# A change to a kernel

A Trainium2 kernel in Tile. Each change is traced through the code before it is run; then its result is given, and at the end why.

## The inputs

From the reference program:

~~~python
D_MODEL = 1024
BATCH = 1
SEQ = 1024
DEPTH = 2
CHUNK = 64
RMS_EPS = 1e-6
M_HEADS = 4
M_HEAD_DIM = D_MODEL // 4
M_WIDTH = M_HEADS * M_HEAD_DIM
CONV_K = 4
P_GROUPS = 4
P_WINDOWS = (2, 4, 8, 16)
P_GROUP_DIM = D_MODEL // 4
P_WIDTH = P_GROUPS * P_GROUP_DIM
A_IN = 3 * M_WIDTH + 2 * M_HEADS + 2 * P_WIDTH
A_OUT_IN = M_WIDTH + P_WIDTH
C_HEADS = 8
QK_NOPE = 128
QK_ROPE = 64
QK_HEAD = QK_NOPE + QK_ROPE
V_HEAD = 128
Q_LORA = 384
KV_LORA = 256
C_WIDTH = C_HEADS * V_HEAD
C_IN = Q_LORA + KV_LORA + QK_ROPE + C_WIDTH
ROPE_THETA = 10000.0
Q_BLOCK = 128
N_A = (DEPTH + 1) // 2
N_C = DEPTH // 2
kernel_name = 'hybrid_mlstm_pool_mla_stream'
_drawn_inputs = setup_inputs
def setup_inputs(seed: int = 0) -> dict:
    key = jax.random.key(seed)
    ks = list(jax.random.split(key, 32))
    f32 = jnp.float32
    def normal(shape, scale):
        return jax.random.normal(ks.pop(), shape, f32) * scale
    def gain(shape):
        return 1.0 + normal(shape, 0.02)
    x = normal((BATCH, SEQ, D_MODEL), 1.0)
    offsets = jax.random.randint(ks.pop(), (BATCH, 1), 0, 64) * CHUNK
    positions = (offsets + jnp.arange(SEQ)[None, :]).astype(jnp.int32)
    a_b_if = jnp.concatenate([normal((N_A, M_HEADS), 0.1),
                              jnp.linspace(3.0, 6.0, M_HEADS)[None, :] + normal((N_A, M_HEADS), 0.1)], axis=-1)
    return {
        'x': x,
        'positions': positions,
        'a_norm_g': gain((N_A, D_MODEL)),
        'a_w_in': normal((N_A, D_MODEL, A_IN), D_MODEL ** -0.5),
        'a_b_if': a_b_if,
        'a_conv_w': normal((N_A, CONV_K, M_WIDTH), CONV_K ** -0.5),
        'a_conv_b': normal((N_A, M_WIDTH), 0.02),
        'a_w_q': normal((N_A, M_HEADS, M_HEAD_DIM, M_HEAD_DIM), M_HEAD_DIM ** -0.5),
        'a_w_k': normal((N_A, M_HEADS, M_HEAD_DIM, M_HEAD_DIM), M_HEAD_DIM ** -0.5),
        'a_w_v': normal((N_A, M_HEADS, M_HEAD_DIM, M_HEAD_DIM), M_HEAD_DIM ** -0.5),
        'a_head_norm_g': gain((N_A, M_WIDTH)),
        'a_skip': gain((N_A, M_WIDTH)),
        'a_pool_w': normal((N_A, P_GROUPS, P_GROUP_DIM, P_GROUP_DIM), P_GROUP_DIM ** -0.5),
        'a_pool_scale': 1.0 + normal((N_A, P_WIDTH), 0.1),
        'a_w_out': normal((N_A, A_OUT_IN, D_MODEL), A_OUT_IN ** -0.5),
        'c_norm_g': gain((N_C, D_MODEL)),
        'c_w_in': normal((N_C, D_MODEL, C_IN), D_MODEL ** -0.5),
        'c_q_norm_g': gain((N_C, Q_LORA)),
        'c_kv_norm_g': gain((N_C, KV_LORA)),
        'c_w_uq': normal((N_C, Q_LORA, C_HEADS * QK_HEAD), Q_LORA ** -0.5),
        'c_w_ukv': normal((N_C, KV_LORA, C_HEADS * (QK_NOPE + V_HEAD)), KV_LORA ** -0.5),
        'c_qn_g': gain((N_C, QK_HEAD)),
        'c_kn_g': gain((N_C, QK_HEAD)),
        'c_w_out': normal((N_C, C_WIDTH, D_MODEL), C_WIDTH ** -0.5),
    }
def setup_inputs(seed=0):
    import zlib
    import numpy as np
    out = dict(_drawn_inputs(seed))
    spreads = {}
    factors = {'a_norm_g': 3.109,
     'a_conv_b': 4.9,
     'a_head_norm_g': 8.0,
     'a_skip': 8.0,
     'c_norm_g': 8.0,
     'c_q_norm_g': 8.0,
     'c_kv_norm_g': 8.0,
     'c_qn_g': 8.0,
     'c_kn_g': 8.0}
    for name, (base, spread) in spreads.items():
        noise = np.random.default_rng([zlib.crc32(name.encode()), seed]).standard_normal(out[name].shape)
        drawn = base * np.exp(spread * noise) if base else spread * noise
        out[name] = __import__('jax').numpy.asarray(drawn.astype(out[name].dtype))
    for name, factor in factors.items():
        out[name] = (out[name] * factor).astype(out[name].dtype)
    return out
~~~

## The kernel

This version passes the check below. Parts that the changes do not touch are left out, as marked.

~~~python
import numpy as np
from contextlib import ExitStack
import concourse.bacc as bacc
import concourse.bass as bass
import concourse.tile as tile
from concourse import mybir
from concourse.bass_utils import run_bass_kernel_spmd
from concourse.masks import make_identity
F32 = mybir.dt.float32
F32R = mybir.dt.float32r
I32 = mybir.dt.int32
AF = mybir.ActivationFunctionType
ALU = mybir.AluOpType
PSUM = bass.MemoryType.PSUM
DRAM = bass.MemoryType.DRAM
AX = mybir.AxisListType
P = 128
S = 1024
D = 1024
NT = S // P
KD = D // P
HALF = 512
EPS = 1e-6
M_HEADS = 4
HD = 256
WINDOWS = (2, 4, 8, 16)
C_HEADS = 8
NOPE = 128
ROPE = 64
QKH = NOPE + ROPE
QL = 384
KVL = 256
QL_T = QL // P
KVL_T = KVL // P
A_XM, A_OM, A_GATE, A_ZM, A_XP, A_ZP = 0, 1024, 2048, 2056, 3080, 4104
C_CQ, C_CKV, C_KPE, C_Z = 0, QL, QL + KVL, QL + KVL + ROPE
# ... lines 37 to 45 stand in the diff
    from fractions import Fraction
    out = []
    rest = value
    top = 0
    while Fraction(2) ** (top + 1) <= rest:
        top += 1
    lsb = top - bits + 1
    for _ in range(n):
        unit = Fraction(2) ** lsb
        q = int(rest / unit)
        out.append(float(q * unit))
        rest -= q * unit
        lsb -= bits
    return out
def _two_pi():
    from fractions import Fraction
    digits = "6.28318530717958647692528676655900576839433879875021164194988918461563281"
    whole, frac = digits.split(".")
    return Fraction(int(whole + frac), 10 ** len(frac))
def hybrid(tc, ins, consts, out, dbg=None):
    nc = tc.nc
    ctx = ExitStack()
    with ctx:
        _hybrid(ctx, tc, nc, ins, consts, out, dbg)
def _hybrid(ctx, tc, nc, ins, consts, out, dbg):
    V, A, G, T, SY = nc.vector, nc.scalar, nc.gpsimd, nc.tensor, nc.sync
    x_in = ins["x"][0]
    out_d = out[0]
    def pool(name, bufs=1, **kw):
        return tc.tile_pool(name=name, bufs=bufs, reuse_waits="tile", **kw)
    cp = ctx.enter_context(tc.tile_pool(name="const", bufs=1))
    dp = ctx.enter_context(tc.tile_pool(name="dram", bufs=1, space=DRAM))
    pmm = ctx.enter_context(tc.tile_pool(name="pmm", bufs=5, space=PSUM))
    ptr = ctx.enter_context(tc.tile_pool(name="ptr", bufs=3, space=PSUM))
    y_d = dp.tile([2 * D, S], F32, name="y_d")
    x1_d = dp.tile([S, D], F32, name="x1_d")
    rr_d = dp.tile([M_HEADS, 2, TRI[4]], F32, name="rr_d")
    z_d = dp.tile([D, S], F32, name="z_d")
    oz_d = dp.tile([D, S], F32, name="oz_d")
    rk_d = dp.tile([C_HEADS, S], F32, name="rk_d")
    ident = cp.tile([P, P], F32, name="ident")
    make_identity(nc, ident)
    identr = cp.tile([P, P], F32R, name="identr")
    V.tensor_copy(identr[:], ident[:])
# ... lines 90 to 92 left out
    pieces = []
    def add_rows(name, ap, n):
        nonlocal at
        pieces.append((at, n, ap))
        col[name] = at
        at += n
    add_rows("conv_w", ins["a_conv_w"][0].rearrange("c (k p) -> (c k) p", p=P), 32)
    add_rows("conv_b", ins["a_conv_b"].rearrange("o (k p) -> (o k) p", p=P), 8)
    add_rows("head_g", ins["a_head_norm_g"].rearrange("o (k p) -> (o k) p", p=P), 8)
    add_rows("skip", ins["a_skip"].rearrange("o (k p) -> (o k) p", p=P), 8)
    add_rows("pool_s", ins["a_pool_scale"].rearrange("o (k p) -> (o k) p", p=P), 8)
    add_rows("c_norm_g", ins["c_norm_g"].rearrange("o (k p) -> (o k) p", p=P), 8)
    add_rows("q_norm_g", ins["c_q_norm_g"].rearrange("o (k p) -> (o k) p", p=P), QL_T)
    add_rows("kv_norm_g", ins["c_kv_norm_g"].rearrange("o (k p) -> (o k) p", p=P), KVL_T)
    add_rows("qn_g", ins["c_qn_g"][:, 0:NOPE], 1)
    add_rows("kn_g", ins["c_kn_g"][:, 0:NOPE], 1)
    cols = cp.tile([P, P], F32, name="cols")
    def load_columns():
        G.memset(rows[:], 0.0)
        for r0, n, ap in pieces:
            SY.dma_start(rows[r0:r0 + n, :], ap)
# ... lines 114 to 116 left out
    def gcol(name, i=0):
        c = col[name] + i
        return cols[:, c:c + 1]
    def split(hi, lo, src, hi_eng="pool"):
        if hi_eng == "pool":
            i = G.tensor_scalar(hi, src, 1.0, 1.0, ALU.mult, ALU.mult)
        elif hi_eng == "act":
            i = A.copy(hi, src)
        else:
            i = V.tensor_copy(hi, src)
        return i, V.tensor_tensor(lo, src, hi.bitcast(F32), ALU.subtract)
    def split_scaled(hi, lo, src, scale):
        A.activation(hi, src, AF.Copy if isinstance(scale, float) else AF.Identity, scale=scale)
        V.scalar_tensor_tensor(lo, src, scale, hi.bitcast(F32), ALU.mult, ALU.subtract)
    def split_psum(hi, lo, src):
        A.copy(hi, src)
        V.tensor_tensor(lo, src, hi.bitcast(F32), ALU.subtract)
    def mm3(acc, terms, start=True, stop=True):
        n = len(terms)
        for i, ((lh, ll), (rh, rl)) in enumerate(terms):
            T.matmul(acc, lh, rh, start=start and i == 0, stop=False)
            T.matmul(acc, lh, rl, start=False, stop=False)
            T.matmul(acc, ll, rh, start=False, stop=stop and i == n - 1)
    wpool = {}
    def wload(shape, src, hi_eng="pool", own=None, into=None):
        n = int(np.prod(shape[1:]))
        queue = wpool.get("queue", SY)
        wp, WN, nst, nsp = wpool["now"] if own is None else own
        sp_, nst = wpool.get("stage", (wp, nst)) if own is None else (wp, nst)
        st = sp_.tile([P, WN], F32, name="w_st", tag="w_st", bufs=nst)
        if into is not None:
            flat = "p k n -> p (k n)"
            queue.dma_start(st[:, :n].rearrange("p (k n) -> p k n", n=shape[2]), src)
            split(into[0][:].rearrange(flat), into[1][:].rearrange(flat), st[:, :n], hi_eng)
            return into
        hi = wp.tile([P, WN], F32R, name="w_hi", tag="w_hi", bufs=nsp)
        lo = wp.tile([P, WN], F32R, name="w_lo", tag="w_lo", bufs=nsp)
        if len(shape) == 3:
            sv = st[:, :n].rearrange("p (k n) -> p k n", n=shape[2])
            hv = hi[:, :n].rearrange("p (k n) -> p k n", n=shape[2])
            lv = lo[:, :n].rearrange("p (k n) -> p k n", n=shape[2])
        else:
            sv, hv, lv = st[:, :n], hi[:, :n], lo[:, :n]
        queue.dma_start(sv, src)
        insts = split(hi[:, :n], lo[:, :n], st[:, :n], hi_eng)
        if wpool.pop("behind", None):
            for i in insts:
                tc.keep_in_program_order(i)
        return hv, lv
    def rstd_of(dst, ssq, n):
        V.tensor_scalar(dst, ssq, 1.0 / n, EPS, ALU.mult, ALU.add)
        shape = list(dst.shape)
        G.tensor_tensor(dst, dst, mhalf[:shape[0], 0:1].to_broadcast(shape), ALU.pow)
# ... lines 170 to 188 left out
    def om_weights(h):
        width = HD + (8 if h == M_HEADS - 1 else 0)
        c0 = A_OM + h * HD
        res = []
        for kk in range(2):
            wh, wl = wload([P, 4, width], w_in[kk * 512:(kk + 1) * 512, c0:c0 + width].rearrange("(k p) n -> p k n", p=P))
# ... lines 195 to 199 left out
        ps = pmm.tile([P, 512], F32, name="om_ps", tag="mm")
# ... lines 201 to 207 left out
    with pool("xload") as tp:
# ... lines 209 to 217 left out
        ws = om_weights(M_HEADS - 1)
# ... lines 219 to 226 left out
        def x_norm(j):
            xt = xts[j]
            rs = tp.tile([P, 1], F32, name="x_rs", tag="x_rs", bufs=4)
            sq = tp.tile([P, D], F32, name="x_sq", tag="x_sq", bufs=1)
# ... lines 231 to 233 left out
        def x_turn(j):
            xt = xts[j]
            js = slice(j * P, (j + 1) * P)
# ... lines 237 to 255 left out
    def feat_pieces(c0, use, w=None):
        wh, wl = w or feat_w(c0)
        for half in range(2):
# ... lines 259 to 263 left out
    def run(gen, n=10 ** 6):
        for _ in range(n):
            if next(gen, gen) is gen:
                return
# ... lines 268 to 324 left out
        for half in range(2):
# ... lines 326 to 331 left out
    def zm_pieces(h, xcs, ws=(None, None)):
# ... lines 333 to 363 left out
        ps = ptr.tile([P, 512], F32, name="g_ps", tag="tr")
# ... lines 365 to 429 left out
    class Chunk:
# ... lines 431 to 440 left out
        def v(self, xhl, wv):
            xh, xl = xhl
            vh = hb.tile([P, 4, HD + 2], F32R, name="vh", tag="vh", bufs=1)
            vl = hb.tile([P, 4, HD + 2], F32R, name="vl", tag="vl", bufs=1)
            V.tensor_copy(vh[:, :, HD:HD + 2], vones[:].unsqueeze(1).broadcast_to([P, 4, 2]))
            V.tensor_copy(vl[:, :, HD:HD + 2], vzero[:].unsqueeze(1).broadcast_to([P, 4, 2]))
            for jj in range(2):
                ps = pmm.tile([P, 512], F32, name="v_ps", tag="mm")
                for j2 in range(2):
                    js = slice((2 * jj + j2) * P, (2 * jj + j2 + 1) * P)
                    mm3(ps[:, j2 * HD:(j2 + 1) * HD],
                        [((xh[:, k, js], xl[:, k, js]), (wv[0][:, k, :], wv[1][:, k, :])) for k in range(2)])
                pv = ps[:].rearrange("p (j d) -> p j d", d=HD)
                split_psum(vh[:, 2 * jj:2 * jj + 2, 0:HD], vl[:, 2 * jj:2 * jj + 2, 0:HD], pv)
            self.vh, self.vl = vh, vl
        def kq(self, chl, wk, wq):
            ch, cl = chl
# ... lines 458 to 475 left out
        def decay(self):
            h, c, rb = self.h, self.c, self.rb
            for i in range(4):
                tr = slice(TRI[i], TRI[i + 1])
# ... lines 480 to 482 left out
        def scores(self):
# ... lines 484 to 486 left out
            for i in range(4):
                n = HALF - i * P
                ks = slice(i * P, (i + 1) * P)
                tr = slice(TRI[i], TRI[i + 1])
# ... lines 491 to 494 left out
        def update(self):
            h, kf, vh, vl = self.h, self.kf, self.vh, self.vl
# ... lines 497 to 515 left out
        def outputs(self, sig):
            h, c, sh, sl_, vh, vl, qh, ql = self.h, self.c, self.sh, self.sl, self.vh, self.vl, self.qh, self.ql
            self.hs = hs = hb.tile([P, 4, HD], F32, name="hs", tag="hs", bufs=1)
            ssq = hb.tile([P, 4], F32, name="h_ssq", tag="h_ssq", bufs=2)
            for j in range(4):
# ... lines 521 to 528 left out
                if self.state is not None:
                    sth, stl = self.state
                    pi = pmm.tile([P, 512], F32, name="i_ps", tag="mm")
                    js = slice(j * P, (j + 1) * P)
# ... lines 533 to 542 left out
                sq = hb.tile([P, HD], F32, name="h_sq", tag="h_sq", bufs=1)
# ... lines 544 to 560 left out
    for h in reversed(range(M_HEADS)):
# ... lines 562 to 573 left out
        else:
            sig = new_sig()
            ws = om_weights(h)
# ... lines 577 to 618 left out
    w_out = ins["a_w_out"][0]
    octx = ExitStack()
# ... lines 621 to 637 left out
    wo = [load_wo(0, 0)]
# ... lines 639 to 649 left out
    def norm_stats(tp, srcs):
        ssq = tp.tile([P, 4], F32, name="nt_ssq", tag="nt_ssq", bufs=2)
        for j, xt in enumerate(srcs):
            sq = tp.tile([P, D], F32, name="nt_sq", tag="nt_sq", bufs=1)
# ... lines 654 to 658 left out
    def norm_turn(srcs, gname, hi_of, lo_of):
        for k in range(KD):
# ... lines 661 to 663 left out
            split_scaled(hi_of(k), lo_of(k), ps[:], gcol(gname, k))
    halves = []
    def x1_turn(half):
        hs_ = slice(half * HALF, (half + 1) * HALF)
        norm_turn([t[:] for t in halves[half]], "c_norm_g", lambda k: x1h[:, k, hs_], lambda k: x1l[:, k, hs_])
    for half in range(2):
        if half == 1:
            sctx.close()
            del wpool["stage"]
            x1p = x1n_ctx.enter_context(pool("x1n"))
            x1h = x1p.tile([P, KD, S], F32R, name="x1h")
            x1l = x1p.tile([P, KD, S], F32R, name="x1l")
        x1t = []
        halves.append(x1t)
        for ch in range(2):
            cs = slice(ch * HALF, (ch + 1) * HALF)
            pss = []
            for j in range(4):
                ps = pmm.tile([P, 512], F32, name="o_ps", tag="mm")
                pss.append(ps)
            for n in range(8):
# ... lines 685 to 687 left out
                wh, wl = wo.pop(0) if wo else load_wo(n, ch)
                if ch == 0 and n >= 4:
                    j = 4 * half + n - 4
                    xt = op.tile([P, D], F32, name="x1t", tag="x1t", bufs=8)
                    SY.dma_start(xt[:], x_in[j * P:(j + 1) * P, :])
                    x1t.append(xt)
                for j in range(4):
                    js = slice(j * P, (j + 1) * P)
                    mm3(pss[j][:], [((yh[:, k, js], yl[:, k, js]), (wh[:, k, :], wl[:, k, :])) for k in range(2)],
                        start=n == 0, stop=n == 7)
                if half == 0 and ch == 1:
                    load_y(1, n)
            for j in range(4):
                V.tensor_tensor(x1t[j][:, cs], pss[j][:], x1t[j][:, cs], ALU.add)
            if half == 1 and ch == 0:
                x1_turn(0)
        for j in range(4):
            rowsl = slice((4 * half + j) * P, (4 * half + j + 1) * P)
            SY.dma_start(x1_d[rowsl, :], x1t[j][:])
            if dbg and "x1" in dbg:
                SY.dma_start(dbg["x1"][rowsl, :], x1t[j][:])
        norm_stats(op, [t[:] for t in x1t])
    yctx.close()
    w_c = ins["c_w_in"][0]
    CW = C_Z // 2
    cctx = ExitStack()
    cin = cctx.enter_context(pool("cin"))
    u = cin.tile([P, NT, C_Z], F32, name="u", bufs=1)
    def u_weights(c0):
        ws = []
        for k0 in range(0, KD, 3):
            kn = min(3, KD - k0)
            wh, wl = wload([P, kn, CW], w_c[k0 * P:(k0 + kn) * P, c0:c0 + CW].rearrange("(k p) n -> p k n", p=P))
            ws += [(wh[:, k, :], wl[:, k, :]) for k in range(kn)]
        return ws
    def u_tiles(c0, ws, js):
        for j in js:
            sl = slice(j * P, (j + 1) * P)
            ps = pmm.tile([P, 512], F32, name="u_ps", tag="mm")
            mm3(ps[:, 0:CW], [((x1h[:, k, sl], x1l[:, k, sl]), ws[k]) for k in range(KD)])
            A.copy(u[:, j, c0:c0 + CW], ps[:, 0:CW])
    ws = u_weights(0)
    u_tiles(0, ws, range(0, 4))
# ... lines 731 to 742 stand in the diff
    RH = ROPE // 2
    def rope(rp, src, cg, sg, n, eng):
        shape = [P, n, ROPE]
        ra = rp.tile(shape, F32, name="rope_a", tag=f"rope_a{n}", bufs=1 if n == NT else 2)
        rb = rp.tile(shape, F32, name="rope_b", tag=f"rope_b{n}", bufs=1 if n == NT else 2)
        eng.tensor_tensor(ra[:], src, cg, ALU.mult)
        eng.tensor_tensor(rb[:], src, sg, ALU.mult)
        eng.tensor_tensor(ra[:, :, 0:RH], ra[:, :, 0:RH], rb[:, :, RH:ROPE], ALU.subtract)
        eng.tensor_tensor(ra[:, :, RH:ROPE], ra[:, :, RH:ROPE], rb[:, :, 0:RH], ALU.add)
        return ra
    def rope_tables(rp, cgk, sgk):
        posi = rp.tile([NT, P], I32, name="posi")
        SY.dma_start(posi[:], ins["positions"].rearrange("o (j p) -> (o j) p", p=P))
        posf = rp.tile([NT, P], F32, name="posf")
        V.tensor_copy(posf[:], posi[:])
        pp = ptr.tile([P, 512], F32, name="pos_ps", tag="tr")
        T.transpose(pp[:, 0:NT], posf[:], ident[0:NT, 0:NT])
# ... lines 760 to 762 left out
        SY.dma_start(freq[:], consts["inv_freq"].to_broadcast([P, RH]))
        gains = rp.tile([P, 2, ROPE], F32, name="gains")
        SY.dma_start(gains[:, 0, :], ins["c_qn_g"][:, NOPE:QKH].to_broadcast([P, ROPE]))
        SY.dma_start(gains[:, 1, :], ins["c_kn_g"][:, NOPE:QKH].to_broadcast([P, ROPE]))
        sh3 = [P, NT, RH]
        ang = rp.tile(sh3, F32, name="ang")
        V.tensor_tensor(ang[:], post[:].unsqueeze(2).broadcast_to(sh3), freq[:].unsqueeze(1).broadcast_to(sh3), ALU.mult)
# ... lines 770 to 776 left out
        V.tensor_scalar(k1[:], ang[:], float(1 / (4096 * two_pi)), magic, ALU.mult, ALU.add)
        V.tensor_scalar(k1[:], k1[:], magic, None, ALU.subtract)
        def sub(k, part):
            V.scalar_tensor_tensor(r[:], k[:], -part, r[:], ALU.mult, ALU.add)
        V.scalar_tensor_tensor(r[:], k1[:], -big[0], ang[:], ALU.mult, ALU.add)
        sub(k1, big[1])
        sub(k1, big[2])
        V.tensor_scalar(k2[:], r[:], float(1 / two_pi), magic, ALU.mult, ALU.add)
# ... lines 785 to 789 left out
        V.tensor_scalar(k2[:], r[:], pi32, float(-two_pi), ALU.is_gt, ALU.mult)
        V.tensor_tensor(k1[:], r[:], k2[:], ALU.add)
        V.tensor_scalar(k2[:], r[:], -pi32, float(two_pi), ALU.is_lt, ALU.mult)
        V.tensor_tensor(r[:], k1[:], k2[:], ALU.add)
# ... lines 794 to 796 left out
        A.activation(sn[:], r[:], AF.Sin)
        V.scalar_tensor_tensor(cn[:], r[:], -1.0, r[:], ALU.mult, ALU.max)
        V.tensor_scalar(cn[:], cn[:], -1.0, float(np.float32(np.pi / 2)), ALU.mult, ALU.add)
        A.activation(cn[:], cn[:], AF.Sin)
        for w, cg, sg in ((0, cgq, sgq), (1, cgk, sgk)):
            for part in range(2):
                cs = slice(part * RH, (part + 1) * RH)
                gv = gains[:, w, cs].unsqueeze(1).broadcast_to(sh3)
                G.tensor_tensor(cg[:, :, cs], cn[:], gv, ALU.mult)
                G.tensor_tensor(sg[:, :, cs], sn[:], gv, ALU.mult)
    cgk = cin.tile([P, NT, ROPE], F32, name="cgk", bufs=1)
    sgk = cin.tile([P, NT, ROPE], F32, name="sgk", bufs=1)
    def c_stats(half):
        for c0, n in ((C_CQ, QL), (C_CKV, KVL)):
            ssq = cin.tile([P, 4], F32, name="c_ssq", tag="c_ssq", bufs=2)
            for j in range(4):
                sq = cin.tile([P, QL], F32, name="c_sq", tag="c_sq", bufs=1)
                A.activation(sq[:, 0:n], u[:, 4 * half + j, c0:c0 + n], AF.Square, accum_out=ssq[:, j:j + 1])
            rs = cin.tile([P, 4], F32, name="c_rs", tag="c_rs", bufs=2)
            rstd_of(rs[:], ssq[:], n)
            for j in range(4):
                uv = u[:, 4 * half + j, c0:c0 + n]
                V.tensor_scalar(uv, uv, rs[:, j:j + 1], None, ALU.mult)
    def c_turn(half):
        hs_ = slice(half * HALF, (half + 1) * HALF)
        for c0, n, gname, dh, dl in ((C_CQ, QL, "q_norm_g", cqh, cql), (C_CKV, KVL, "kv_norm_g", ckh, ckl)):
            for k in range(n // P):
                ps = ptr.tile([P, 512], F32, name="c_ps", tag="tr")
                for j in range(4):
                    T.transpose(ps[:, j * P:(j + 1) * P], u[:, 4 * half + j, c0 + k * P:c0 + (k + 1) * P], ident[:])
                split_scaled(dh[:, k, hs_], dl[:, k, hs_], ps[:], gcol(gname, k))
    def z_block(h):
        wh, wl = wload([P, KD, P], w_c[:, C_Z + h * P:C_Z + (h + 1) * P].rearrange("(k p) n -> p k n", p=P))
        for half in range(2):
            hs_ = slice(half * HALF, (half + 1) * HALF)
            ps = pmm.tile([P, 512], F32, name="z_ps", tag="mm")
            mm3(ps[:], [((wh[:, k, :], wl[:, k, :]), (x1h[:, k, hs_], x1l[:, k, hs_])) for k in range(KD)])
            zt = x1p.tile([P, HALF], F32, name="zt", tag="zt", bufs=3)
            A.activation(zt[:], ps[:], AF.Silu)
            SY.dma_start(z_d[h * P:(h + 1) * P, hs_], zt[:])
    u_tiles(0, ws, range(4, NT))
    with pool("rope") as rp:
        rope_tables(rp, cgk, sgk)
    ws = u_weights(CW)
    u_tiles(CW, ws, range(0, 4))
    c_stats(0)
    u_tiles(CW, ws, range(4, NT))
# ... lines 844 to 847 left out
    for j in range(NT):
        sq = cin.tile([P, ROPE], F32, name="kpe_sq", tag="kpe_sq", bufs=2)
        A.activation(sq[:], kpe[:, j, :], AF.Square, accum_out=sskpe[:, j:j + 1])
    kr = rope(cin, kpe, cgk[:], sgk[:], NT, G)
    krh = cin.tile([P, NT, 2, ROPE], F32R, name="krh", bufs=1)
    krl = cin.tile([P, NT, 2, ROPE], F32R, name="krl", bufs=1)
    for i in range(2):
        V.tensor_copy(krh[:, :, i, :], kr[:])
        V.tensor_tensor(krl[:, :, i, :], kr[:], krh[:, :, i, :].bitcast(F32), ALU.subtract)
    z_block(1)
    c_turn(1)
    z_block(2)
    for src, dst in ((krh, kroh), (krl, krol)):
        for half in range(2):
            ps = ptr.tile([P, 512], F32R, name="kr_ps", tag="tr")
            for j in range(4):
# ... lines 864 to 879 stand in the diff
            rq = ap_.tile([P, 2, NT], F32, name="rq", tag="rq", bufs=2)
            for hh in range(2):
                qnh = ap_.tile([P, S], F32R, name="qnh", tag="qnh", bufs=3)
                qnl = ap_.tile([P, S], F32R, name="qnl", tag="qnl", bufs=3)
                qro = ap_.tile([P, S], F32R, name="qro", tag="qro", bufs=3)
                res.append((qnh, qnl, qro, rq[:, hh, :]))
            for half in range(2):
                raws, ros = [], []
                for j in range(4 * half, 4 * half + 4):
                    js = slice(j * P, (j + 1) * P)
                    ps = pmm.tile([P, 512], F32, name="q_ps2", tag="mm")
                    mm3(ps[:, 0:2 * QKH], [((cqh[:, k, js], cql[:, k, js]), (wh[:, k, :], wl[:, k, :])) for k in range(QL_T)])
                    raw = ap_.tile([P, 2, QKH], F32, name="q_raw", tag="q_raw", bufs=4)
                    A.copy(raw[:].rearrange("p h d -> p (h d)"), ps[:, 0:2 * QKH])
                    for hh in range(2):
                        sq = ap_.tile([P, QKH], F32, name="q_sq", tag="q_sq", bufs=1)
                        A.activation(sq[:], raw[:, hh, :], AF.Square, accum_out=ssq[:, hh, j:j + 1])
                    sh3 = [P, 2, ROPE]
                    rr = rope(ap_, raw[:, :, NOPE:QKH], cgq[:, j, :].unsqueeze(1).broadcast_to(sh3),
                              sgq[:, j, :].unsqueeze(1).broadcast_to(sh3), 2, G)
                    ro = ap_.tile([P, 2, 2, ROPE], F32R, name="q_ro", tag="q_ro", bufs=4)
                    split(ro[:, :, 0, :], ro[:, :, 1, :], rr[:])
                    raws.append(raw)
                    ros.append(ro)
                    yield
                hs_ = slice(half * HALF, (half + 1) * HALF)
                for hh in range(2):
                    qnh, qnl, qro, _ = res[hh]
                    ps = ptr.tile([P, 512], F32, name="qT_ps", tag="tr")
                    for j in range(4):
                        T.transpose(ps[:, j * P:(j + 1) * P], raws[j][:, hh, 0:NOPE], ident[:])
                    split_scaled(qnh[:, hs_], qnl[:, hs_], ps[:], gcol("qn_g"))
                yield
                for hh in range(2):
                    qnh, qnl, qro, _ = res[hh]
                    ps = ptr.tile([P, 512], F32R, name="qr_ps", tag="tr")
# ... lines 916 to 966 stand in the diff
            sps = {}
            def scores(jt):
                js = slice(jt * P, (jt + 1) * P)
                n = (jt + 1) * P
                cut = n if n <= HALF else ((jt + 2) // 2) * P
                chunks = [(0, cut)] + ([(cut, n)] if cut < n else [])
                sp = ap_.tile([P, S], F32, name="sp", tag="sp", bufs=SP_BUFS)
                mx = ap_.tile([P, 4], F32, name="mx", tag="mx", bufs=6)
                for b, (c0, c1) in enumerate(chunks):
                    ps = pmm.tile([P, 512], F32, name="s2_ps", tag="mm")
                    cs = slice(c0, c1)
                    w = c1 - c0
                    for i, (l, r_) in enumerate(((qnh, knh), (qnh, knl), (qnl, knh), (qro, kroh), (qro, krol))):
                        T.matmul(ps[:, 0:w], l[:, js], r_[:, cs], start=i == 0, stop=i == 4)
                    if c1 == n:
                        V.memset(ps[0:64, w - 64:w], -1.0e34)
                    V.tensor_tensor_reduce(sp[:, cs], ps[:, 0:w], rkb[:, cs], 1.0,
                                           -3.0e38 if b == 0 else mx[:, b - 1:b], ALU.mult, ALU.max, mx[:, b:b + 1])
                nb = len(chunks)
                V.tensor_scalar(mx[:, 2:3], mx[:, nb - 1:nb], rq[:, jt:jt + 1], -1.0, ALU.mult, ALU.mult)
                A.activation(sp[:, 0:n], sp[:, 0:n], AF.Exp, bias=mx[:, 2:3], scale=rq[:, jt:jt + 1], accum_out=mx[:, 3:4])
                V.reciprocal(mx[:, 3:4], mx[:, 3:4])
                V.tensor_scalar(sp[:, 0:n], sp[:, 0:n], mx[:, 3:4], None, ALU.mult)
                sps[jt] = sp
            pts = {}
            def turn(jt):
                grp, jj = divmod(jt, 2)
                sp = sps.pop(jt)
                for blk in range(jt // 4 + 1):
                    if jj == 0:
                        pth = ap_.tile([P, 4, 2, P], F32R, name="pth", tag="pth", bufs=PT_BUFS)
                        ptl = ap_.tile([P, 4, 2, P], F32R, name="ptl", tag="ptl", bufs=PT_BUFS)
                        pts[jt // 2, blk] = (pth, ptl)
                    pth, ptl = pts[jt // 2, blk]
                    nbk = min(4, jt + 1 - 4 * blk)
                    ps = ptr.tile([P, 512], F32, name="pT_ps", tag="tr")
                    for i in range(nbk):
                        T.transpose(ps[:, i * P:(i + 1) * P], sp[:, (4 * blk + i) * P:(4 * blk + i + 1) * P], ident[:])
                    pv = ps[:, 0:nbk * P].rearrange("p (i t) -> p i t", t=P)
                    split_psum(pth[:, 0:nbk, jj, :], ptl[:, 0:nbk, jj, :], pv)
            def values(jt):
                grp = jt // 2
                ts_ = slice(grp * 2 * P, (grp + 1) * 2 * P)
                zt = ap_.tile([P, 2 * P], F32, name="z2", tag="z2", bufs=3)
                SY.dma_start(zt[:], z_d[h * P:(h + 1) * P, ts_])
                po = pmm.tile([P, 512], F32, name="po", tag="mm")
                for i in range(jt + 1):
                    pth, ptl = pts[grp, i // 4]
                    lo_ = 0 if i < jt else 1
                    ph = pth[:, i % 4, lo_:2, :].rearrange("p a t -> p (a t)")
                    pl = ptl[:, i % 4, lo_:2, :].rearrange("p a t -> p (a t)")
                    mm3(po[:, lo_ * P:2 * P], [((vh[:, i, :], vl[:, i, :]), (ph, pl))], start=i == 0, stop=i == jt)
                V.tensor_tensor(zt[:], po[:, 0:2 * P], zt[:], ALU.mult)
                SY.dma_start(oz_d[h * P:(h + 1) * P, ts_], zt[:])
            return scores, turn, values
        later, after = [], []
        def turn_next():
            turn_, values_, j = later.pop(0)
            turn_(j)
            if after:
# ... lines 1027 to 1052 stand in the diff
                    turn_next()
            for _ in fill:
                pass
        while later:
# ... lines 1057 to 1085 stand in the diff
TC_KW = dict(schedule_with_timeline_sim=True)
def _consts():
    inv_freq = (10000.0 ** (-np.arange(0, ROPE, 2, dtype=np.float64) / ROPE)).astype(np.float32)
    corr = np.ones((4, 16), np.float32)
    for g, w in enumerate(WINDOWS):
        for t in range(w - 1):
            corr[g, t] = w / (t + 1.0)
    return {"inv_freq": inv_freq[None, :], "pool_corr": corr.reshape(1, 64)}
def kernel(**inputs):
    nc = bacc.Bacc("TRN2", target_bir_lowering=False, num_devices=1)
    arrays, ins, consts = {}, {}, {}
    for name in _INS:
        a = np.ascontiguousarray(inputs[name])
        arrays[f"in_{name}_dram"] = a
        ins[name] = nc.dram_tensor(f"in_{name}_dram", a.shape, mybir.dt.from_np(a.dtype), kind="ExternalInput").ap()
    for name, a in _consts().items():
        arrays[f"const_{name}_dram"] = a
        consts[name] = nc.dram_tensor(f"const_{name}_dram", a.shape, mybir.dt.from_np(a.dtype), kind="ExternalInput").ap()
    out = nc.dram_tensor("out_0_dram", (1, S, D), F32, kind="ExternalOutput").ap()
    with tile.TileContext(nc, **TC_KW) as tc:
        hybrid(tc, ins, consts, out)
    r = run_bass_kernel_spmd(nc, [arrays], core_ids=[0])
    return r.results[0]["out_0_dram"]
~~~

## The check

Each version is built for the chip and then run in the instruction-level simulator with its race detector on. The run must end, and the outputs must be finite and agree with the reference within bounds. A version can fail by a data race, a semaphore race, a deadlock, NaN or inf, wrong values, a read of memory that it has not written, or a refusal by the build. The simulator fills memory that was never written with NaN and refuses most reads of bytes that still belong to an earlier tile. Tile gives a tile its slot at its first write; tiles of one tag take their slots in the order in which the code first writes them, while other ready work may be reordered; a deadlock over slots is found when the kernel is built. The race detector takes semaphore waits and drains, with what follows from them, as order. Queue order serves between TensorE's matmuls and transposes, except in the row-tile case below; on another engine it does not order a compute instruction's write after an earlier compute instruction's read, whatever the distance. It also counts as data races, when nothing orders them, two engines on one PSUM bank and 32-partition quadrant, reads included; two matmuls from different row tiles of one tiling mode into one bank and quadrant; and two Pool instructions in which different Q7 cores both read or both write the same 16 partitions, the cores being counted from each operand's start partition. A wait on an engine's compute instruction covers its earlier compute instructions. Most reads of SBUF or PSUM bytes last written under another tensor's name are refused, padding included.

## Change 1, to the kernel above

~~~diff
--- before.py
+++ after.py
@@ -37,9 +37,9 @@
 PT_BUFS = 3
 SP_BUFS = 4
 LOOK = 2
-RKB = 1
 STAGE = 8
 EARLY = 3
+OUT_AHEAD = 3
 PAD = 15
 TRI = (0, 512, 896, 1152, 1280)
 def _parts(value, bits, n):
@@ -731,12 +731,12 @@
     x1_turn(1)
     octx.close()
     lc = ctx.enter_context(pool("lc", side="right"))
-    cqh = lc.tile([P, QL_T, S], F32R, name="cqh")
-    cql = lc.tile([P, QL_T, S], F32R, name="cql")
-    ckh = lc.tile([P, KVL_T, S], F32R, name="ckh")
-    ckl = lc.tile([P, KVL_T, S], F32R, name="ckl")
-    kroh = lc.tile([P, S], F32R, name="kroh")
-    krol = lc.tile([P, S], F32R, name="krol")
+    cqh = lc.tile([P, QL_T, S], F32R, name="cqh", tag="cqh", bufs=1)
+    cql = lc.tile([P, QL_T, S], F32R, name="cql", tag="cql", bufs=1)
+    ckh = lc.tile([P, KVL_T, S], F32R, name="ckh", tag="ckh", bufs=1)
+    ckl = lc.tile([P, KVL_T, S], F32R, name="ckl", tag="ckl", bufs=1)
+    kroh = lc.tile([P, S], F32R, name="kroh", tag="kroh", bufs=1)
+    krol = lc.tile([P, S], F32R, name="krol", tag="krol", bufs=1)
     sskpe = lc.tile([P, NT], F32, name="sskpe")
     cgq = lc.tile([P, NT, ROPE], F32, name="cgq")
     sgq = lc.tile([P, NT, ROPE], F32, name="sgq")
@@ -864,16 +864,64 @@
                 T.transpose(ps[:, j * P:(j + 1) * P], src[:, 4 * half + j, :, :].rearrange("p a b -> p (a b)"), identr[:])
             A.copy(dst[:, half * HALF:(half + 1) * HALF], ps[:].bitcast(F32))
     cctx.close()
+    kctx = ExitStack()
+    wkv_own = (kctx.enter_context(pool("weights_kv", side="right")), KVL_T * 2 * P, 1, 1)
+    kvp = kctx.enter_context(pool("attn_kv", side="right"))
+    w_ukv = ins["c_w_ukv"][0]
+    def kv_head(h, res):
+        wh, wl = wload([P, KVL_T, 2 * P], w_ukv[:, h * 2 * P:(h + 1) * 2 * P].rearrange("(k p) n -> p k n", p=P), own=wkv_own)
+        knh = kvp.tile([P, S], F32R, name="knh", tag="knh", bufs=2)
+        knl = kvp.tile([P, S], F32R, name="knl", tag="knl", bufs=2)
+        vh = kvp.tile([P, NT, P], F32R, name="vh2", tag="vh2", bufs=2)
+        vl = kvp.tile([P, NT, P], F32R, name="vl2", tag="vl2", bufs=2)
+        rkb = kvp.tile([P, S], F32, name="rkb", tag="rkb", bufs=1)
+        res += [knh, knl, vh, vl, rkb]
+        ssq = kvp.tile([P, NT], F32, name="k_ssq", tag="k_ssq", bufs=2)
+        raws = []
+        for jj in range(4):
+            j0 = 2 * jj
+            ps = pmm.tile([P, 512], F32, name="kv_ps", tag="mm")
+            for j2 in range(2):
+                js = slice((j0 + j2) * P, (j0 + j2 + 1) * P)
+                mm3(ps[:, j2 * 2 * P:(j2 + 1) * 2 * P],
+                    [((ckh[:, k, js], ckl[:, k, js]), (wh[:, k, :], wl[:, k, :])) for k in range(KVL_T)])
+            pv = ps[:].rearrange("p (j a d) -> p j a d", a=2, d=P)
+            raw = kvp.tile([P, 2, P], F32, name="k_raw", tag="k_raw", bufs=4)
+            A.copy(raw[:], pv[:, :, 0, :])
+            split_psum(vh[:, j0:j0 + 2, :], vl[:, j0:j0 + 2, :], pv[:, :, 1, :])
+            for j2 in range(2):
+                sq = kvp.tile([P, P], F32, name="k_sq", tag="k_sq", bufs=1)
+                A.activation(sq[:], raw[:, j2, :], AF.Square, accum_out=ssq[:, j0 + j2:j0 + j2 + 1])
+            raws.append(raw)
+            yield
+        rk = kvp.tile([P, NT], F32, name="rk", tag="rk", bufs=2)
+        V.tensor_tensor(ssq[:], ssq[:], sskpe[:], ALU.add)
+        rstd_of(rk[:], ssq[:], QKH)
+        for half in range(2):
+            ps = ptr.tile([P, 512], F32, name="kT_ps2", tag="tr")
+            for j in range(4):
+                T.transpose(ps[:, j * P:(j + 1) * P], raws[2 * half + j // 2][:, j % 2, :], ident[:])
+            hs_ = slice(half * HALF, (half + 1) * HALF)
+            split_scaled(knh[:, hs_], knl[:, hs_], ps[:], gcol("kn_g"))
+            yield
+        ps = ptr.tile([P, 512], F32, name="rk_ps", tag="tr")
+        T.transpose(ps[0:NT, 0:P], rk[:], ident[:])
+        rkr = kvp.tile([NT, P], F32, name="rkr", tag="rkr", bufs=1)
+        V.tensor_copy(rkr[:], ps[0:NT, 0:P])
+        SY.dma_start(rk_d[h, :].rearrange("(j p) -> j p", p=P), rkr[:])
+        SY.dma_start(rkb[:], rk_d[h:h + 1, :].to_broadcast([P, S]))
+    qs, kvs = {}, {}
+    kv0 = kv_head(0, kvs.setdefault(0, []))
     for h in range(3, C_HEADS):
         z_block(h)
+        run(kv0, 1 if h < 5 else 2)
+    run(kv0)
     x1n_ctx.close()
     wctx.close()
-    with ExitStack() as kctx:
+    with kctx:
         wq_own = (kctx.enter_context(pool("weights_q")), QL_T * 2 * QKH, 1, 1)
-        wkv_own = (kctx.enter_context(pool("weights_kv")), KVL_T * 2 * P, 1, 1)
         ap_ = kctx.enter_context(pool("attn"))
         w_uq = ins["c_w_uq"][0]
-        w_ukv = ins["c_w_ukv"][0]
         def q_pair(hp2, res):
             wh, wl = wload([P, QL_T, 2 * QKH], w_uq[:, hp2 * 2 * QKH:(hp2 + 1) * 2 * QKH].rearrange("(k p) n -> p k n", p=P), own=wq_own)
             ssq = ap_.tile([P, 2, NT], F32, name="q_ssq", tag="q_ssq", bufs=2)
@@ -916,51 +964,10 @@
                     for j in range(4):
                         T.transpose(ps[:, j * P:(j + 1) * P], ros[j][:, hh, :, :].rearrange("p a b -> p (a b)"), identr[:])
                     A.copy(qro[:, hs_], ps[:].bitcast(F32))
+                rh = rq[:, :, 4 * half:4 * half + 4]
+                rstd_of(rh, ssq[:, :, 4 * half:4 * half + 4], QKH)
+                V.tensor_scalar(rh, rh, QKH ** -0.5, None, ALU.mult)
                 yield
-            rstd_of(rq[:], ssq[:], QKH)
-            V.tensor_scalar(rq[:], rq[:], QKH ** -0.5, None, ALU.mult)
-        def kv_head(h, res):
-            wh, wl = wload([P, KVL_T, 2 * P], w_ukv[:, h * 2 * P:(h + 1) * 2 * P].rearrange("(k p) n -> p k n", p=P), own=wkv_own)
-            knh = ap_.tile([P, S], F32R, name="knh", tag="knh", bufs=2)
-            knl = ap_.tile([P, S], F32R, name="knl", tag="knl", bufs=2)
-            vh = ap_.tile([P, NT, P], F32R, name="vh2", tag="vh2", bufs=2)
-            vl = ap_.tile([P, NT, P], F32R, name="vl2", tag="vl2", bufs=2)
-            rkb = ap_.tile([P, S], F32, name="rkb", tag="rkb", bufs=RKB)
-            res += [knh, knl, vh, vl, rkb]
-            ssq = ap_.tile([P, NT], F32, name="k_ssq", tag="k_ssq", bufs=2)
-            raws = []
-            for jj in range(4):
-                j0 = 2 * jj
-                ps = pmm.tile([P, 512], F32, name="kv_ps", tag="mm")
-                for j2 in range(2):
-                    js = slice((j0 + j2) * P, (j0 + j2 + 1) * P)
-                    mm3(ps[:, j2 * 2 * P:(j2 + 1) * 2 * P],
-                        [((ckh[:, k, js], ckl[:, k, js]), (wh[:, k, :], wl[:, k, :])) for k in range(KVL_T)])
-                pv = ps[:].rearrange("p (j a d) -> p j a d", a=2, d=P)
-                raw = ap_.tile([P, 2, P], F32, name="k_raw", tag="k_raw", bufs=4)
-                A.copy(raw[:], pv[:, :, 0, :])
-                split_psum(vh[:, j0:j0 + 2, :], vl[:, j0:j0 + 2, :], pv[:, :, 1, :])
-                for j2 in range(2):
-                    sq = ap_.tile([P, P], F32, name="k_sq", tag="q_sq", bufs=1)
-                    A.activation(sq[:], raw[:, j2, :], AF.Square, accum_out=ssq[:, j0 + j2:j0 + j2 + 1])
-                raws.append(raw)
-                yield
-            rk = ap_.tile([P, NT], F32, name="rk", tag="rk", bufs=2)
-            V.tensor_tensor(ssq[:], ssq[:], sskpe[:], ALU.add)
-            rstd_of(rk[:], ssq[:], QKH)
-            for half in range(2):
-                ps = ptr.tile([P, 512], F32, name="kT_ps2", tag="tr")
-                for j in range(4):
-                    T.transpose(ps[:, j * P:(j + 1) * P], raws[2 * half + j // 2][:, j % 2, :], ident[:])
-                hs_ = slice(half * HALF, (half + 1) * HALF)
-                split_scaled(knh[:, hs_], knl[:, hs_], ps[:], gcol("kn_g"))
-            yield
-            ps = ptr.tile([P, 512], F32, name="rk_ps", tag="tr")
-            T.transpose(ps[0:NT, 0:P], rk[:], ident[:])
-            rkr = ap_.tile([NT, P], F32, name="rkr", tag="rkr", bufs=1)
-            V.tensor_copy(rkr[:], ps[0:NT, 0:P])
-            SY.dma_start(rk_d[h, :].rearrange("(j p) -> j p", p=P), rkr[:])
-            SY.dma_start(rkb[:], rk_d[h:h + 1, :].to_broadcast([P, S]))
         def attend(h, q, kv):
             qnh, qnl, qro, rq = q
             knh, knl, vh, vl, rkb = kv
@@ -1027,26 +1034,52 @@
                 after.pop()()
             if j % 2 == 1:
                 after.append(lambda: values_(j))
-        qs, kvs = {}, {}
+        kv1 = kv_head(1, kvs.setdefault(1, []))
+        q0 = q_pair(0, qs.setdefault(0, []))
         def ahead(h):
-            if h + 1 < C_HEADS:
+            if h == 0:
+                yield from q0
+                yield from kv1
+            elif h + 1 < C_HEADS:
                 yield from kv_head(h + 1, kvs.setdefault(h + 1, []))
                 yield
             if h % 2 == 1 and h + 1 < C_HEADS:
                 yield from q_pair((h + 1) // 2, qs.setdefault((h + 1) // 2, []))
-        for _ in q_pair(0, qs.setdefault(0, [])):
-            pass
-        for _ in kv_head(0, kvs.setdefault(0, [])):
-            pass
+            if h + 1 == C_HEADS:
+                yield from out_ahead()
+        def out_ahead():
+            wh = lc.tile([P, OUT_AHEAD, D], F32R, name="woh", tag="cqh", bufs=1)
+            wl = lc.tile([P, OUT_AHEAD, D], F32R, name="wol", tag="cql", bufs=1)
+            oh = lc.tile([P, 2, S], F32R, name="oh0", tag="ckh", bufs=1)
+            ol = lc.tile([P, 2, S], F32R, name="ol0", tag="ckl", bufs=1)
+            for k in range(OUT_AHEAD):
+                st = wq_own[0].tile([P, wq_own[1]], F32, name="wo_st", tag="w_st", bufs=1)
+                SY.dma_start(st[:, 0:D], w_out[k * P:(k + 1) * P, :])
+                split(wh[:, k, :], wl[:, k, :], st[:, 0:D])
+                wo.append((wh[:, k, :], wl[:, k, :]))
+                yield
+                if k < 2:
+                    st = ap_.tile([P, S], F32, name="o_st", tag="qro", bufs=3)
+                    SY.dma_start(st[:], oz_d[k * P:(k + 1) * P, :])
+                    split(oh[:, k, :], ol[:, k, :], st[:])
+                    os_.append((oh[:, k, :], ol[:, k, :]))
+                    yield
+        w_out = ins["c_w_out"][0]
+        wo, os_ = [], []
+        run(kv1, 3)
+        run(q0, 6)
         for h in range(C_HEADS):
             fill = ahead(h)
-            pieces = 7 if h % 2 == 0 else 19
+            if h == 0:
+                plan = (2, 4, 5, 6, 8, 9, 10, 11)
+            else:
+                plan = [(8 if h % 2 == 0 else 20) * (jt + 1) // NT for jt in range(NT)]
             done = 0
             scores, turn, values = attend(h, qs[h // 2][h % 2], kvs[h])
             for jt in range(NT):
                 scores(jt)
                 later.append((turn, values, jt))
-                while done < pieces * (jt + 1) // NT:
+                while done < plan[jt]:
                     next(fill, None)
                     done += 1
                 if len(later) > LOOK:
@@ -1057,29 +1090,41 @@
             turn_next()
         if after:
             after.pop()()
-    w_out = ins["c_w_out"][0]
     with ExitStack() as octx:
-        wpool["now"] = (octx.enter_context(pool("weights_o")), D, 2, KD)
+        wpool["now"] = (octx.enter_context(pool("weights_o")), D, 4, KD - OUT_AHEAD)
+        wpool["queue"] = A
         op = octx.enter_context(pool("cout"))
-        oh = op.tile([P, KD, S], F32R, name="oh", bufs=1)
-        ol = op.tile([P, KD, S], F32R, name="ol", bufs=1)
-        ws = []
-        for k in range(KD):
-            ws.append(wload([P, D], w_out[k * P:(k + 1) * P, :]))
-        for k in range(KD):
-            os_ = op.tile([P, S], F32, name="os", bufs=2)
-            SY.dma_start(os_[:], oz_d[k * P:(k + 1) * P, :])
-            split(oh[:, k, :], ol[:, k, :], os_[:])
-        for j in range(NT):
-            js = slice(j * P, (j + 1) * P)
-            xr = op.tile([P, D], F32, name="x1r", bufs=2)
-            SY.dma_start(xr[:], x1_d[js, :])
-            for ch in range(2):
+        for k in range(2, KD):
+            if k >= OUT_AHEAD:
+                wo.append(wload([P, D], w_out[k * P:(k + 1) * P, :]))
+            st = op.tile([P, S], F32, name="os", bufs=2)
+            A.dma_start(st[:], oz_d[k * P:(k + 1) * P, :])
+            if k == 2:
+                oh = lc.tile([P, S], F32R, name="oh2", tag="kroh", bufs=1)
+                ol = lc.tile([P, S], F32R, name="ol2", tag="krol", bufs=1)
+            else:
+                oh = op.tile([P, S], F32R, name="oh", bufs=KD - 3)
+                ol = op.tile([P, S], F32R, name="ol", bufs=KD - 3)
+            split(oh[:], ol[:], st[:])
+            os_.append((oh, ol))
+        for j0 in range(0, NT, 2):
+            parts = [(j, ch) for j in (j0, j0 + 1) for ch in range(2)]
+            xrs, pss = {}, {}
+            for j in (j0, j0 + 1):
+                xrs[j] = op.tile([P, D], F32, name="x1r", bufs=4)
+                SY.dma_start(xrs[j][:], x1_d[j * P:(j + 1) * P, :])
+            steps = [(k, p) for k in range(KD) for p in parts] if j0 == 0 else [(k, p) for p in parts for k in range(KD)]
+            for k, (j, ch) in steps:
+                js = slice(j * P, (j + 1) * P)
                 cs = slice(ch * HALF, (ch + 1) * HALF)
-                ps = pmm.tile([P, 512], F32, name="f_ps", tag="mm")
-                mm3(ps[:], [((oh[:, k, js], ol[:, k, js]), (ws[k][0][:, cs], ws[k][1][:, cs])) for k in range(KD)])
-                V.tensor_tensor(xr[:, cs], ps[:], xr[:, cs], ALU.add)
-                SY.dma_start(out_d[js, cs], xr[:, cs])
+                if k == 0:
+                    pss[j, ch] = pmm.tile([P, 512], F32, name="f_ps", tag="mm")
+                ps, xr = pss[j, ch], xrs[j]
+                mm3(ps[:], [((os_[k][0][:, js], os_[k][1][:, js]), (wo[k][0][:, cs], wo[k][1][:, cs]))],
+                    start=k == 0, stop=k == KD - 1)
+                if k == KD - 1:
+                    V.tensor_tensor(xr[:, cs], ps[:], xr[:, cs], ALU.add)
+                    SY.dma_start(out_d[js, cs], xr[:, cs])
 _INS = ['x', 'positions', 'a_norm_g', 'a_w_in', 'a_b_if', 'a_conv_w', 'a_conv_b', 'a_w_q', 'a_w_k', 'a_w_v',
         'a_head_norm_g', 'a_skip', 'a_pool_w', 'a_pool_scale', 'a_w_out', 'c_norm_g', 'c_w_in', 'c_q_norm_g',
         'c_kv_norm_g', 'c_w_uq', 'c_w_ukv', 'c_qn_g', 'c_kn_g', 'c_w_out']
~~~

### Trace

**Step 1. Hunks in order.**
- Constants: `RKB` goes, `OUT_AHEAD = 3` comes.
- `lc`: six tiles get explicit tags with `bufs=1`; shapes stay.
- `kv_head` moves up into right-side pools `weights_kv` and `attn_kv`, with a `k_sq` tag of its own and a yield per half. Head 0 is interleaved with `z_block(3..7)`.
- `q_pair`: the `rq` computation is split by half.
- Driver: `kv1` and `q0` are partly run, then follow `plan`. `out_ahead` puts three `w_out` slabs and two `oz_d` slabs into the tags `cqh`, `cql`, `ckh`, `ckl`, and uses `w_st` and `qro` for staging.
- Output phase: loads on the Activation queue, remaining slabs in `weights_o`, `cout`, `kroh`, `krol`; four PSUM tiles are open for the first pair of row tiles.

**Step 2. Names and scopes.** Is `RKB` still read anywhere printed? Its only use was the removed `bufs=RKB`; the new code has `bufs=1`. `wo`, `os_` and `w_out` are rebound in `_hybrid` before `out_ahead` first runs at h=7. The earlier `load_wo` closure over `w_out` has finished by then, since all its calls stand in the o_ps loop. `oh`, `wh` and `st` inside `out_ahead` are local. `kv_head` reads `w_ukv` and `wkv_own`, both set before `kv0`.

**Step 3. Pool stacks.** Do the closings nest? Right side: `lc`, `weights_kv`, `attn_kv`. Left side: `x1n` and the `wctx` weights close after the right pools opened, but they are on the other side. Later `weights_q` and `attn` open on the left, and `with kctx:` closes attn, weights_q, attn_kv, weights_kv. Each side is last-in first-out.

**Step 4. kv0 pieces.** Yields of `kv_head`: 4 for `jj`, 2 for the halves, so 6, then the tail. Calls: h=3 one, h=4 one, h=5 two, h=6 two, h=7 up to two: up to eight calls, so the seventh runs the tail. `run(kv0)` on an exhausted generator returns. Inputs `ckh`, `ckl`, `sskpe` and `mhalf` are written before: `c_turn(1)` and the `sskpe` loop stand above, `c_turn(0)` would be in the left-out 844-847, and the old kernel read it just after. Four `k_raw` slots hold exactly the four raws. `w_st`, `w_hi`, `w_lo` have one slot each and kv1's load comes after kv0's last matmul.

**Step 5. q0 against scores of head 0.** `q_pair` yields per half: 4 for j, 1 after qT, 1 after the new `rh` lines: 12 in all. `run(q0, 6)` ends after half 0 with `rq[:, :, 0:4]` final. `scores(0..3)` read `qnh[:, js]` with js below 512 and `rq[:, jt]` with jt at most 3: all written. `plan` = (2, 4, 5, 6, ...): after `scores(3)` six calls are done, the sixth being yield 12. So half 1, with `rq[:, :, 4:8]`, is emitted before `scores(4)`. Had the plan given 5 there, `rq` would be unwritten; it gives 6. Then call 7 is kv1 yield 4, call 8 yield 5, call 9 yield 6, call 10 the tail (after `scores(6)`), and call 11 returns None. kvs[1] is complete before h=1.

**Step 6. The half-size `rstd_of`.** `rh` is [P, 2, 4] out of [P, 2, 8]. The multiply-add reads `ssq[:, :, 4*half:...]`, whose four columns for both heads came from that half's Square accumulations. The Pool pow takes a 3-D broadcast of `mhalf` in SBUF, with all 128 partitions starting at 0, so each core works on its own 16. The V write, G pow and V scale are Tile-tracked across engines. Nothing is read unwritten.

**Step 7. `rkb` with one slot.** kv1's `rkb` is first written after `scores(6)` of head 0, but `scores(7)` still reads kv0's `rkb`. Is this a slot cycle? The new write needs `scores(7)` done; `scores(7)` needs `knh`, `qnh`, a `pmm` bank, an `sp` slot and the old `rkb`, none of which comes from the new DMA. Other ready work may pass the blocked write. For odd h the counts are 2, 5, 7, so call 7 lands at jt=2 and `scores(3..7)` must pass it. The only consumer of the new `rkb` is the next head's scores, after those. `rkr` is read by the rk_d DMA, which is not behind the `rkb` slot. No cycle.

**Step 8. Other pieces.** Even h from 2: 8 calls, 7 needed. Odd h up to 5: kv 7 plus q 13 with the end; the rest drains in `for _ in fill`. `qnh` with 3 slots: the next pair at h odd needs two, one spare and the one of the even head, which is finished apart from already emitted reads. `rq` has 2 slots and one older pair is live. These close.

**Step 9. `out_ahead` slots.** `woh` and `wol` are 3×1024 floats, as `cqh`: last readers are the `q_pair(3)` matmuls, drained at h=5. `oh0`, `ol0` are 2×1024, as `ckh`: last readers `kv_head(7)` at h=6. `wo_st` is 1152 wide with only 0:D written and read. `o_st` takes two `qro` slots: pair 3 holds two, head 6's scores are all emitted, so the spare and head 6's slot serve without touching head 7's. `oz_d` rows 0:256 belong to heads 0 and 1; their values were popped long before. Each slice read later was written under the new name.

**Step 10. Output phase.** For k=2, `oh2` takes `kroh`, whose last reader, `scores(7)` of head 7, is already emitted. k=3..7: five `oh` and `ol` slots, five `w_hi` and `w_lo` slots: exact. `wo` holds 3+5 and `os_` 2+1+5, both indexed 0..7. `oz_d` rows up to 1023 are written by the drained `later` and `after`, tracked through the DRAM tile. Plain loads on Activation are legal HWDGE; different queues matter only without a completion wait, and Tile supplies it.

PSUM: j0=0 holds four of five `mm` banks, each a whole bank with `start` only at k=0, i=0. The Trainium skill's PSUM page says `first_mm` clears the bank's bits on the quadrants written, so interleaving groups that each start is safe in separate banks, which they are. For j0=2, per part k runs 0..7; the add frees each bank. `x1r` has four slots, two per pair.

**Step 11. Space.** Attention, bytes per partition: lc 24576+16384+8192+32+4096 = 53280. Right kv pools 6144+16384+16384+4096+4096+512+512+128 = 48256. weights_q 13824. attn 128+128+36864+6144+768+2048+4096+16384+192+24576+3072 = 94400. Total 209760 against about 212,800, leaving about 3,000 for `const`. The old total was 512 less. Visible constants are `ident`, `identr` and `cols`, 1536 bytes, plus small ones in left-out lines; `rows` would add 512. It probably fits, but the hidden lines keep it open.

z phase: the new right pools of 48256 replace `cin` (about 41100) plus the open `rope` pool (about 7800), beside the same x1n, weights and lc, so the peak is not raised. Output: 53280 + weights_o 57344 + cout 65536 = 176160, below before.

**Step 12. Forecast.** No fault was found. The riskiest new access is `scores(4)` of head 0 reading `qnh` and `rq` of half 1, closed by `plan[3] = 6`. Next is the reuse of `ckh` for `oh0`, closed by the drain of `fill` at h=6. What remains is the 512-byte growth with a partly hidden constant pool. The version is expected to pass.

Verdict before the run: it passes the check (chance of passing: 84 in 100).

### Result

The version passed the check.

## Why change 1 passed

A near version read memory that it had not written, or went out of bounds:

~~~text
RuntimeError: Attempt to read data for sbuf tensor qro_8715 (id: 944) accessed memory that's potentially conflicting with
  - x1h_6623 (line 673, 
~~~

From that version to this one (the hunks that bear on the fault; 3 others are left out):

~~~diff
--- before.py
+++ after.py
@@ -1045,9 +1046,33 @@
             if h % 2 == 1 and h + 1 < C_HEADS:
                 yield from q_pair((h + 1) // 2, qs.setdefault((h + 1) // 2, []))
-        run(kv1, 4)
+            if h + 1 == C_HEADS:
+                yield from out_ahead()
+        def out_ahead():
+            wh = lc.tile([P, OUT_AHEAD, D], F32R, name="woh", tag="cqh", bufs=1)
+            wl = lc.tile([P, OUT_AHEAD, D], F32R, name="wol", tag="cql", bufs=1)
+            oh = lc.tile([P, 2, S], F32R, name="oh0", tag="ckh", bufs=1)
+            ol = lc.tile([P, 2, S], F32R, name="ol0", tag="ckl", bufs=1)
+            for k in range(OUT_AHEAD):
+                st = wq_own[0].tile([P, wq_own[1]], F32, name="wo_st", tag="w_st", bufs=1)
+                SY.dma_start(st[:, 0:D], w_out[k * P:(k + 1) * P, :])
+                split(wh[:, k, :], wl[:, k, :], st[:, 0:D])
+                wo.append((wh[:, k, :], wl[:, k, :]))
+                yield
+                if k < 2:
+                    st = ap_.tile([P, S], F32, name="o_st", tag="qro", bufs=3)
+                    SY.dma_start(st[:], oz_d[k * P:(k + 1) * P, :])
+                    split(oh[:, k, :], ol[:, k, :], st[:])
+                    os_.append((oh[:, k, :], ol[:, k, :]))
+                    yield
+        w_out = ins["c_w_out"][0]
+        wo, os_ = [], []
+        run(kv1, 3)
         run(q0, 6)
         for h in range(C_HEADS):
             fill = ahead(h)
-            pieces = 10 if h == 0 else 8 if h % 2 == 0 else 20
+            if h == 0:
+                plan = (2, 4, 5, 6, 8, 9, 10, 11)
+            else:
+                plan = [(8 if h % 2 == 0 else 20) * (jt + 1) // NT for jt in range(NT)]
             done = 0
             scores, turn, values = attend(h, qs[h // 2][h % 2], kvs[h])
@@ -1055,5 +1080,5 @@
                 scores(jt)
                 later.append((turn, values, jt))
-                while done < pieces * (jt + 1) // NT:
+                while done < plan[jt]:
                     next(fill, None)
                     done += 1
~~~

The change is most exposed at head 0. Only half of `q0` is emitted before its scores begin, and `scores(4)` is the first to read columns from 512 on of `qnh`, `qnl` and `qro`. `q_pair` yields six times per half: four for `j`, one after the `qT_ps` turn, one after the `qr_ps` turn and the `rh` lines. `run(q0, 6)` covers half 0. With `plan = (2, 4, 5, 6, 8, ...)`, six fill calls are done before `scores(4)`, so `A.copy(qro[:, hs_], ...)` for half 1 is emitted first.

The near version used `pieces = 10`, giving 1, 2, 3, 5 calls after jt 0 to 3. The fifth ends at the yield after the `qnh`/`qnl` split. The `qro` copy belongs to the sixth, which came after `scores(4)`. The message fits: a read of `qro_8715` touched bytes last held by `x1h_6623`. It does not print the reading instruction; `scores(4)` is likely.

The rule comes from the code and the message: Tile orders conflicting accesses in the order the code emits them and cannot supply a write emitted after its read. Starting `kv1` with 3 instead of 4 calls moves one piece behind `q0`; it does not protect `qro`. `OUT_AHEAD` and the `lc` tags play no part in that fault.

On a chip. No chip run of this version is shown, and a pass in the simulator leaves that open.

The trace in hindsight. Step 5 decided it: it counted 12 yields, six before the loop and six by `plan[3]`, and noted that 5 would be too few, which is the near version's count. It named only `rq` as unwritten in that case; `qro` would be missing too. Step 2 is false in one detail: `wo = [load_wo(0, 0)]` is a call of `load_wo` that stands before the `o_ps` loop. It too runs before `w_out` is rebound, so the conclusion holds. The step 11 sums recount to 209760, about 3,000 below the limit of about 212,800. Step 3 (the side of the `wctx` weights), step 4 (`c_turn(0)`) and step 11 (the rest of `const`) rested on left-out lines; the pass settles that the build fits and the slots do not deadlock.

To carry over. When a producer generator is interleaved with its consumer, count the calls made before each consumer trip and compare them with the yield that follows the last write that trip reads, for every tile it reads.
